# Two transformer blocks with attention, pooling, gated recurrence and feed-forward layers

A Trainium2 kernel in raw Bass, and a series of changes to it. Each change is traced through the code, then its result is given.

The kernel builds one step list per engine: each `Queue` records waits and instructions, and `play` emits them inside one `nc.Block()`. A `mark` returns a (semaphore, count) token; `Buf` and `Pair` keep the tokens of the last writer and the readers, `Ring` hands them out in turn, and later steps wait on those tokens. TensorE multiplies weights cut into hi and lo parts into four pairs of PSUM banks, ScalarE and VectorE evacuate them, GpSimd shares the arithmetic in SBUF, and SP issues the transfers. `x`, the attention output and one norm row are parked in DRAM between phases, each `Dma` object counting 16 per transfer. Where memory is handed from one phase to the next, `fence()` collects the last token of the four compute engines and the queues wait for it.

## The inputs

The reference program's inputs, by name, type and shape:

~~~text
x: float32 [1, 1024, 1024]
p: float32 [1, 1, 1024, 256]
norm_mix: float32 [1, 1024]
w_in: float32 [1, 1024, 4096]
w_pool: float32 [1, 4, 128, 128]
pool_scale: float32 [1, 512]
w_branch_a: float32 [1, 512, 1024]
w_branch_b: float32 [1, 512, 1024]
w_out: float32 [1, 1024, 1024]
norm_ffn: float32 [1, 1024]
w_ffn_gate: float32 [1, 1024, 2816]
w_ffn_up: float32 [1, 1024, 2816]
w_ffn_down: float32 [1, 2816, 1024]
norm_ple: float32 [1, 1024]
w_ple_gate: float32 [1, 1024, 1024]
w_ple_proj: float32 [1, 256, 1024]
norm_final: float32 [1024]
c_2: float32 [1, 1024]
w_ada_2: float32 [1, 1024, 6144]
b_ada_2: float32 [1, 6144]
pre_mix_g_2: float32 [1, 1024]
w_in_2: float32 [1, 1024, 2824]
ml_conv_w_2: float32 [1, 4, 1024]
ml_conv_b_2: float32 [1, 1024]
ml_i_b_2: float32 [1, 4]
ml_f_b_2: float32 [1, 4]
ml_norm_g_2: float32 [1, 4, 128]
attn_sinks_2: float32 [1, 8]
attn_norm_g_2: float32 [1, 512]
w_out_2: float32 [1, 1024, 1024]
post_mix_g_2: float32 [1, 1024]
pre_ffn_g_2: float32 [1, 1024]
w_up_2: float32 [1, 1024, 5632]
ffn_conv_w_2: float32 [1, 3, 5632]
ffn_conv_b_2: float32 [1, 5632]
w_down_2: float32 [1, 2816, 1024]
post_ffn_g_2: float32 [1, 1024]
~~~

## The kernel

This version passes the check below. Parts that the changes do not touch are left out, as marked.

~~~python
from contextlib import ExitStack
import numpy as np
import concourse.bass as bass
from concourse import mybir
F32 = mybir.dt.float32
F32R = mybir.dt.float32r
BF16 = mybir.dt.bfloat16
ACT = mybir.ActivationFunctionType
ALU = mybir.AluOpType
AX = mybir.AxisListType
P = 128
T = 1024
D = 1024
KD = D // P
NB = T // P
HALF = 512
NH = T // HALF
EPS = 1e-6
NEG = -1e30
D_POOL = 512
WINDOWS = (2, 4, 8, 16)
D_SB = 512
SB_DIM = 64
D_FF = 2816
KF = D_FF // P
PLE = 256
ML_H, ML_D = 4, 128
ML_CONV = 4
AT_H, AT_KV, AT_DIM = 8, 2, 64
FFN_CONV = 3
FFN_GROUP = 2
EXACT_FROM = 16.0
VEC = {}
# ... lines 34 to 44 left out
N_VEC = _columns()
CONST = {}
N_CONST = 0
# ... lines 48 to 51 left out
def constants():
    p, j = np.arange(P)[:, None], np.arange(P)[None, :]
    table = np.zeros((P, N_CONST), np.float32)
    def put(name, value):
        table[:, CONST[name]:CONST[name] + value.shape[1]] = value
# ... lines 57 to 76 left out
    rope = np.concatenate([np.tile(cos, (4, 1)), np.tile(sin, (4, 1))], axis=1)
    return table, np.ascontiguousarray(rope)
class Queue:
    def __init__(self, sem):
        self.sem, self.count, self.steps, self.passed = sem, 0, [], {}
    def wait(self, *tokens):
        for t in tokens:
            if t is None:
                continue
            if isinstance(t, list):
                self.wait(*t)
            elif self.passed.get(id(t[0]), 0) < t[1]:
                self.passed[id(t[0])] = t[1]
                self.steps.append(("wait", t[0], t[1]))
    def do(self, step, *tokens):
        self.wait(*tokens)
        self.steps.append(("do", step, None))
    def mark(self, step, *tokens):
        self.wait(*tokens)
        self.count += 1
        self.steps.append(("do", step, (self.sem, 1)))
        return (self.sem, self.count)
    def now(self):
        return (self.sem, self.count) if self.count else None
    def play(self, engine):
        for kind, a, b in self.steps:
            if kind == "wait":
                engine.wait_ge(a, b)
            else:
                made = a(engine)
                if b is not None:
                    made.then_inc(b[0], b[1])
class Buf:
    def __init__(self, ap, busy=None):
        self.ap, self.ready, self.busy = ap, [], list(busy or [])
    def written(self, *tokens):
        self.ready, self.busy = list(tokens), []
    def used(self, *tokens):
        self.busy += tokens
class Ring:
    def __init__(self, bufs):
        self.bufs, self.at = bufs, 0
    def take(self):
        b = self.bufs[self.at % len(self.bufs)]
        self.at += 1
        return b
def two_blocks(nc, io, stages=99):
    with ExitStack() as ctx:
        def sb_in(scope, name, shape, dt=F32):
            return scope.enter_context(nc.sbuf_tensor(name, shape, dt))
        def sb(name, shape, dt=F32):
            return sb_in(ctx, name, shape, dt)
        def sem(name):
            return ctx.enter_context(nc.semaphore(name))
# ... lines 131 to 135 left out
        class Dma:
            def __init__(self, name):
                self.sem, self.count = sem(name), 0
            def start(self, queue, out, in_, *tokens):
                queue.wait(*tokens)
                self.count += 16
                queue.steps.append(("do", lambda e: e.dma_start(out, in_), (self.sem, 16)))
                return (self.sem, self.count)
        def fence():
            return [q.now() for q in (act, dve, pe, pool) if q.now()]
        consts = sb("consts", [P, N_CONST])
# ... lines 147 to 159 left out
        psum_mem = ctx.enter_context(nc.psum_tensor("psum_mem", [P, 8, HALF], F32))
        tmps = Ring([Buf(tmp_mem[:, i, :]) for i in range(2)])
        banks = [Buf(psum_mem[:, b, :]) for b in range(8)]
        class Pair:
            def __init__(self, i):
                self.i = i
                self.ap = psum_mem[:, 2 * i:2 * i + 2, :].rearrange("p a b -> p (a b)")
            @property
            def busy(self):
                return banks[2 * self.i].busy + banks[2 * self.i + 1].busy
            def half(self, n):
                return psum_mem[:, 2 * self.i + n, :]
            def written(self, *tokens):
                for b in (2 * self.i, 2 * self.i + 1):
                    banks[b].written(*tokens)
            @property
            def ready(self):
                return banks[2 * self.i].ready
            def used(self, *tokens):
                for b in (2 * self.i, 2 * self.i + 1):
                    banks[b].used(*tokens)
        pairs = Ring([Pair(i) for i in range(4)])
        def const(name, n=P, rows=P):
            return consts[0:rows, CONST[name]:CONST[name] + n]
        def vec(name, i=0, n=1):
            return vecs[:, VEC[name] + i:VEC[name] + i + n]
        def load(dma, out, in_, *w):
            return dma.start(sync, out, in_, *w)
        def a_act(out, in_, func, *w, bias=0.0, scale=1.0):
            return act.mark(lambda e: e.activation(out, in_, func, bias=bias, scale=scale), *w)
        def a_copy(out, in_, *w):
            return act.mark(lambda e: e.copy(out, in_), *w)
        def v_copy(out, in_, *w):
            return dve.mark(lambda e: e.tensor_copy(out, in_), *w)
        def v_tt(out, a, b, op, *w):
            return dve.mark(lambda e: e.tensor_tensor(out, a, b, op), *w)
        def v_ts(out, a, s1, op0, *w, s2=None, op1=None):
            if op1 is None:
                return dve.mark(lambda e: e.tensor_scalar(out, a, s1, None, op0), *w)
            return dve.mark(lambda e: e.tensor_scalar(out, a, s1, s2, op0, op1), *w)
        def v_stt(out, a, s, b, op0, op1, *w):
            return dve.mark(lambda e: e.scalar_tensor_tensor(out=out, in0=a, scalar=s, in1=b, op0=op0, op1=op1), *w)
        def g_tt(out, a, b, op, *w):
            return pool.mark(lambda e: e.tensor_tensor(out, a, b, op), *w)
        def mm(out, lhsT, rhs, start, stop, *w):
            pe.do(lambda e: e.matmul(out, lhsT, rhs, start=start, stop=stop, skip_group_check=True), *w)
        def mm_mark(out, lhsT, rhs, start, stop, *w):
            return pe.mark(lambda e: e.matmul(out, lhsT, rhs, start=start, stop=stop, skip_group_check=True), *w)
        def transpose(out, in_, *w, rows=P):
            ident = consts[0:rows, CONST["ident"]:CONST["ident"] + rows]
            return pe.mark(lambda e: e.transpose(out, in_, ident), *w)
        def split(hi, lo, src, *w, bias=None):
            if bias is None:
                t_hi = a_copy(hi, src, *w)
                t_lo = v_tt(lo, src, hi.bitcast(F32), ALU.subtract, t_hi)
            else:
                t_hi = a_act(hi, src, ACT.Identity, *w, bias=bias)
                t_lo = v_stt(lo, src, bias, hi.bitcast(F32), ALU.add, ALU.subtract, t_hi)
            return [t_hi, t_lo]
# ... lines 219 to 263 left out
        class Weights:
            def __init__(self):
                self.raw = [Buf(w_raw[:, i, :]) for i in range(2)]
                self.dma = [Dma(f"w_load{i}") for i in range(2)]
                self.hi = [Buf(w_hi[:, i, :]) for i in range(2)]
                self.lo = [Buf(w_lo[:, i, :]) for i in range(2)]
                self.loaded = self.cut = self.taken = 0
# ... lines 271 to 278 left out
            def split(self):
                n, i = self.cut, self.cut % 2
                if n >= len(units):
                    return
                self.load()
                self.cut += 1
                width = units[n][1].shape[-1]
                raw, hi, lo = self.raw[i], self.hi[i], self.lo[i]
                t_hi = a_copy(hi.ap[:, 0:width], raw.ap[:, 0:width], raw.ready, hi.busy)
                t_lo = g_tt(lo.ap[:, 0:width], raw.ap[:, 0:width], hi.ap[:, 0:width].bitcast(F32), ALU.subtract,
                            t_hi, raw.ready, lo.busy)
                raw.used(t_hi, t_lo)
                hi.written(t_hi)
                lo.written(t_lo)
            def take(self, name):
                n, i = self.taken, self.taken % 2
                assert units[n][0] == name, (units[n][0], name)
                self.taken += 1
                while self.cut < self.taken:
                    self.split()
                return self.hi[i], self.lo[i]
            def ahead(self):
                while self.cut < min(self.taken + 1, len(units)):
                    self.split()
# ... lines 303 to 324 left out
        def one(name, rhs, blocks=tuple(range(KD)), unit=None):
            out = pairs.take()
            if unit is None:
                unit = weights.take(name)
                weights.ahead()
            for _ in project_steps(out, unit, blocks, rhs, out.busy):
                pass
            return out, out.ready[0]
        def two(names, rhs):
            outs, steps = [], []
            for name in names:
                out = pairs.take()
                outs.append(out)
                steps.append(project_steps(out, weights.take(name), tuple(range(KD)), rhs, out.busy))
            for _ in range(KD):
                for st in steps:
                    next(st)
            for st in steps:
                for _ in st:
                    pass
            weights.ahead()
            return [(out, out.ready[0]) for out in outs]
# ... lines 347 to 349 left out
        dma_x = [Dma(f"dma_x{k}") for k in range(KD)]
        out_dma = Dma("dma_out")
        dma_misc = Dma("dma_misc")
        t_ib = v_copy(ident_bf[:, :], const("ident"), t_const)
        t_cb = v_copy(causal_bf[:, :], const("causal_neg"), t_const)
        t_bb = v_copy(band_bf[:, :], const("band_neg", 2 * P), t_const)
        for q in (pe, act, dve, pool):
            q.wait(t_const, t_vec)
        pe.wait(t_ib, t_cb, t_bb)
        h_busy = [[] for _ in range(KD)]
        h_ready = [[] for _ in range(KD)]
        def h_rhs(ks=range(KD)):
            return [(h_hi[:, k, :], h_lo[:, k, :], h_ready[k]) for k in ks]
        def h_used(mark):
            for k in range(KD):
                h_busy[k].append(mark)
        class SquareSum:
            def __init__(self, row, on_pe=False):
                self.row, self.n, self.total = row, 0, None
                self.out = pairs.take() if on_pe else None
            def add(self, ap, ready, scale=1.0):
                row = self.row
                self.n += 1
                if self.n == 1 and not self.out:
                    self.total = t_sq = a_act(row.ap, ap, ACT.Square, ready, row.busy, scale=scale)
                    return t_sq
                t = tmps.take()
                t_sq = a_act(t.ap, ap, ACT.Square, ready, t.busy, scale=scale)
                t.written(t_sq)
                if self.out:
                    self.total = self.sum_partitions(self.out, t.ap, self.n == 1, self.n == KD, t_sq)
                    t.used(*self.total)
                    return t_sq
                else:
                    add = v_tt if self.n >= KD - 1 else g_tt
                    self.total = add(row.ap, row.ap, t.ap, ALU.add, self.total, t_sq)
                t.used(self.total)
                return t_sq
            def sum_partitions(self, out, ap, start, stop, *w):
                return [mm_mark(out.half(half), const("ones"), ap[:, half * HALF:(half + 1) * HALF], start, stop,
                                out.busy if start else None, *w) for half in range(NH)]
            def inverse(self, eps=EPS, total=None):
                row, total, out, square = self.row, total or self.total, self.out, tmps.take()
                act.do(lambda e: e.preload_act_table_set("natural_log_exp_and_others"))
                if not out:
                    out = pairs.take()
                    total = self.sum_partitions(out, row.ap, True, True, total)
                out.written(*total)
                eps_ap = eps_col[:, 0:1] if eps == EPS else eps_col[:, 1:2]
                marks, made = [], []
                for half in range(NH):
                    cols = slice(half * HALF, (half + 1) * HALF)
                    r, v, sq = row.ap[:, cols], out.half(half), square.ap[:, cols]
                    t = a_act(r, v, ACT.Ln, total[half], row.busy,
                              bias=eps_ap, scale=1.0 / D)
                    t_r = a_act(r, r, ACT.Exp, t, scale=-0.5)
                    t = a_act(sq, r, ACT.Square, t_r, square.busy, scale=(0.5 / D) ** 0.5)
                    t = v_stt(sq, v, D * eps, sq, ALU.add, ALU.mult, t)
                    marks.append(t)
                    made.append(dve.mark((lambda r, sq: lambda e: e.scalar_tensor_tensor(
                        out=r, in0=sq, scalar=1.5, in1=r, op0=ALU.subtract, op1=ALU.mult, reverse0=True))(r, sq), t))
                out.used(*marks)
                square.written(*marks)
                square.used(*made)
                row.written(*made)
        eps_col = sb("eps_col", [P, 2])
        t_eps = [dve.mark(lambda e: e.memset(eps_col[:, 0:1], EPS)),
                 dve.mark(lambda e: e.memset(eps_col[:, 1:2], EPS * EPS))]
        act.wait(t_eps)
        def scaled_to_h(k, c, g):
            t_hi = a_act(h_hi[:, k, :], c.ap, ACT.Copy, c.ready, h_busy[k], scale=g)
            t_lo = v_stt(h_lo[:, k, :], c.ap, g, h_hi[:, k, :].bitcast(F32), ALU.mult, ALU.subtract, t_hi,
                         h_busy[k])
            c.used(t_hi, t_lo)
            h_ready[k], h_busy[k] = [t_hi, t_lo], []
        def unscale(out, ps, *w, factor=1.0, rows=slice(0, P)):
            if factor == 1.0:
                t = v_tt(out, ps.ap[rows, :], norm_row.ap[rows, :], ALU.mult, norm_row.ready, *w)
            else:
                t = v_stt(out, ps.ap[rows, :], factor, norm_row.ap[rows, :], ALU.mult, ALU.mult, norm_row.ready, *w)
            norm_row.used(t)
            return t
        def normed_to_h(chunks, row, gains, shifts):
            for k, c in enumerate(chunks):
                t = tmps.take()
                t_h = v_stt(t.ap, c.ap, gains(k), row.ap, ALU.mult, ALU.mult, c.ready, row.ready, t.busy)
                c.used(t_h)
                t.written(t_h)
                made = split(h_hi[:, k, :], h_lo[:, k, :], t.ap, t_h, h_busy[k], bias=shifts(k))
                t.used(*made)
                h_ready[k], h_busy[k] = made, []
        def load_x(scope, name, source, busy):
            mem = sb_in(scope, name, [P, KD, T])
            chunks = []
            for k in range(KD):
                c = Buf(mem[:, k, :])
                c.written(load(dma_x[k], c.ap, source[k], busy))
                chunks.append(c)
            return chunks
        def finish(chunks):
            for k, c in enumerate(chunks):
                t = out_dma.start(sync, io["out"][k], c.ap, c.ready)
            sync.wait(t)
# ... lines 453 to 469 left out
        dve.wait(free)
        pool.wait(free)
        pads = [[Buf(sb_in(attn, f"q_pad{i}{par}", [P, T])[:, :]) for par in range(2)] for i in range(2)]
        k_feat = [Buf(sb_in(attn, f"k_feat{i}", [P, T])[:, :]) for i in range(2)]
        v_tok = [Buf(sb_in(attn, f"v_tok{i}", [P, T])[:, :]) for i in range(2)]
        pad_zero = []
        for side in pads:
            for par in range(2):
                other = slice(64, 128) if par == 0 else slice(0, 64)
                pad_zero.append(dve.mark((lambda o: lambda e: e.memset(o, 0.0))(side[par].ap[other, :])))
        pe.wait(pad_zero)
        proj_pair = Pair(3)
        def head_rows(par):
            return slice(64 * par, 64 * par + 64)
# ... lines 484 to 491 left out
        def take_k(j, ps, mark):
            k = k_feat[j % 2]
            t = unscale(k.ap, ps, mark, k.busy)
            ps.used(t)
            k.written(t)
# ... lines 497 to 581 left out
        def weigh(tile):
            n, z = tile["at"][5], tile["z"]
            a_t = tile["a"] = a_ring.take()
            t = a_act(a_t.ap[:, 0:n], z.ap[:, 0:n], ACT.Exp, z.ready, a_t.busy)
            z.used(t)
            a_t.written(t)
# ... lines 588 to 640 left out
        PAD = 16
# ... lines 642 to 695 left out
        for m in range(KD):
# ... lines 697 to 723 left out
            ps.used(t2)
            t3 = v_tt(merged[:, m, :], merged[:, m, :], g_b.ap, ALU.add, t, t2)
            g_b.used(t3)
            merged_ready.append(t3)
        merged_to_h(KD - 1)
        outer.close()
        free = fence()
        resident = ExitStack()
        x = load_x(resident, "x_block1", io["x"], free)
        total = SquareSum(norm_row)
        for m in range(KD):
            ps, mark = one("w_out", h_rhs())
            h_used(mark)
            t = v_tt(x[m].ap, x[m].ap, ps.ap, ALU.add, mark, x[m].ready)
            ps.used(t)
            x[m].written(t)
            x[m].used(total.add(x[m].ap, t))
        if stages == 1:
            finish(x)
            resident.close()
            return play(nc, sync, act, dve, pe, pool)
        for k in range(KD):
            scaled_to_h(k, x[k], vec("norm_ffn", k))
        def feed_forward(names, activate, add, start):
            with ExitStack() as s:
                hid_hi = [sb_in(s, f"hid_hi_{names[0]}{i}", [P, FFN_GROUP, T], F32R) for i in range(2)]
                hid_lo = [sb_in(s, f"hid_lo_{names[0]}{i}", [P, FFN_GROUP, T], F32R) for i in range(2)]
                free = fence()
                act.wait(free)
                dve.wait(free)
                ready = [[None] * FFN_GROUP for _ in range(2)]
                busy = [[], []]
                for g in range(n_groups + 1):
                    if g < n_groups:
                        side = g % 2
                        for i in range(FFN_GROUP):
                            t = activate(g * FFN_GROUP + i, start if g + i == 0 else None)
                            made = split(hid_hi[side][:, i, :], hid_lo[side][:, i, :], t.ap, t.ready, busy[side])
                            t.used(*made)
                            ready[side][i] = made
                    if g > 0:
                        side = (g - 1) % 2
                        rhs = [(hid_hi[side][:, i, :], hid_lo[side][:, i, :], ready[side][i])
                               for i in range(FFN_GROUP)]
                        for half in range(2):
                            unit = weights.take("w_down")
                            weights.ahead()
                            for mi in range(4):
                                m = 4 * half + mi
                                ps, mark = one("w_down", rhs, tuple(mi * FFN_GROUP + i for i in range(FFN_GROUP)), unit)
                                add(g - 1, m, ps, mark)
                        busy[side] = [mark]
# ... lines 776 to 856 left out
        def park(chunks, ks=range(KD)):
            done = []
            for k in ks:
                c = chunks[k]
                t = dma_x[k].start(sync, io["x_park"][k], c.ap, c.ready)
                c.used(t)
                done.append(t)
            return done
        parked = []
        ple_total = SquareSum(norm_row)
        feed_forward(("a",), gated_chunk_and_more, add_to_x, total.inverse)
        for _ in modulation:
            pass
        ada.close()
        t = v_stt(gain[:, 0:KD], mod[:, KD:2 * KD], 1.0, vec("pre_mix_g", 0, KD), ALU.add, ALU.mult, mod_ready)
        t = [v_tt(gain[:, 0:KD], gain[:, 0:KD], vec("norm_final", 0, KD), ALU.mult, t),
             v_tt(gain[:, KD:2 * KD], mod[:, 2 * KD:3 * KD], vec("post_mix_g", 0, KD), ALU.mult),
             v_stt(gain[:, 2 * KD:3 * KD], mod[:, 4 * KD:5 * KD], 1.0, vec("pre_ffn_g", 0, KD), ALU.add, ALU.mult),
             v_tt(gain[:, 3 * KD:4 * KD], mod[:, 5 * KD:6 * KD], vec("post_ffn_g", 0, KD), ALU.mult)]
        act.wait(t, mod_ready)
        dve.wait(t)
        if stages == 2:
            finish(x)
            resident.close()
            return play(nc, sync, act, dve, pe, pool)
        free = fence()
        dve.wait(free)
        act.wait(free)
        pool.wait(free)
        row2 = Buf(sb_in(ple, "norm_row2", [P, T])[:, :])
        plain_row = Buf(sb_in(ple, "plain_row", [P, T])[:, :])
        final_total, next_total = SquareSum(plain_row), SquareSum(row2)
        emb = [Buf(sb_in(ple, f"emb{i}", [P, T])[:, :]) for i in range(4)]
        for m in range(KD):
            if m % 4 == 0:
                unit = weights.take("w_pp")
                weights.ahead()
                for mi in range(4):
                    ps, mark = one("w_pp", rhs_p, (2 * mi, 2 * mi + 1), unit)
                    t = a_copy(emb[mi].ap, ps.ap, mark, emb[mi].busy)
                    ps.used(t)
                    emb[mi].written(t)
            if m == 0:
                ple_total.inverse()
            ps, mark = one("w_pg", h_rhs())
            h_used(mark)
            s = tmps.take()
            t = unscale(s.ap, ps, mark, s.busy)
            ps.used(t)
            t = a_act(s.ap, s.ap, ACT.Sigmoid, t)
            t = v_tt(s.ap, s.ap, emb[m % 4].ap, ALU.mult, t, emb[m % 4].ready)
            emb[m % 4].used(t)
            t2 = v_tt(x[m].ap, x[m].ap, s.ap, ALU.add, t, x[m].ready, x[m].busy)
            s.written(t)
            s.used(t2)
            x[m].written(t2)
            x[m].used(final_total.add(x[m].ap, t2), next_total.add(x[m].ap, t2, vec("norm_final", m)))
            parked += park(x, [m])
        if stages == 3:
            finish(x)
            ple.close()
            resident.close()
            return play(nc, sync, act, dve, pe, pool)
        t = v_stt(row2.ap, plain_row.ap, EPS, row2.ap, ALU.mult, ALU.add, final_total.total, next_total.total)
        plain_row.busy = [t]
        next_total.inverse(eps=EPS * EPS, total=t)
        normed_to_h(x, row2, lambda k: gain[:, k:k + 1], lambda k: mod[:, k:k + 1])
        first_at = two(("w_qk_at", "w_qk_at"), h_rhs())
        row_dma = Dma("row_dma")
        parked.append(row_dma.start(sync, io["row_park"], plain_row.ap, final_total.total))
        ple.close()
        resident.close()
        free = fence() + parked
        for q in (act, dve, pool):
            q.wait(free)
        ml = ExitStack()
# ... lines 933 to 1027 left out
        at_scale = AT_DIM ** -0.5
        free = fence()
        for q in (act, dve):
            q.wait(free)
        HG = AT_H // AT_KV
        prob = [[Buf(sb_in(at, f"prob{i}{h}", [P, 2 * P])[:, :]) for h in range(HG)] for i in range(2)]
        prob_t = Ring([Buf(sb_in(at, f"prob_t{i}", [P, 4 * P])[:, :]) for i in range(2)])
        o_tok = Ring([Buf(sb_in(at, f"o_tok{i}", [P, D_SB])[:, :]) for i in range(2)])
        o_out = Ring([Buf(sb_in(at, f"o_out{i}", [P, 4, P])[:, :, :]) for i in range(2)])
        sq_tok = Buf(sb_in(at, "sq_tok", [P, D_SB])[:, :])
        small_mem = sb_in(at, "at_small", [P, 2, 6, AT_H])
        smalls = [Buf(small_mem[:, i]) for i in range(2)]
        pt_banks, o_bank, turn_bank = Ring([banks[2], banks[3]]), banks[4], banks[5]
        o_dma = [Dma(f"o_dma{i}") for i in range(2)]
        o_parked = []
        def attend_scores(n, g):
            first = P if n == 0 else 0
            k0, width = (n - 1) * P + first, 2 * P - first
            sm = smalls[n % 2]
            hs = slice(g * HG, (g + 1) * HG)
            row_max, neg_max, row_sum, sink_e = (sm.ap[:, i, hs] for i in range(4))
            ts = []
            for hh in range(HG):
                h = g * HG + hh
                bank, off = banks[hh // 2], (hh % 2) * 2 * P
                pad = k_pad[g][h % 2]
                s_ap = bank.ap[:, off:off + width]
                mm(s_ap, q_at[h // 2].ap[:, n * P:(n + 1) * P], pad.ap[:, k0:k0 + width], True, False,
                   q_at[h // 2].ready, pad.ready, bank.busy if hh % 2 == 0 else None)
                mark = mm_mark(s_ap, ident_bf[:, :], band_bf[:, first:2 * P], False, True)
                if hh % 2:
                    bank.written(mark)
                    s3 = bank.ap.rearrange("p (a c) -> p a c", a=2)[:, :, 0:width]
                    t = dve.mark((lambda o, i: lambda e: e.tensor_reduce(o, i, AX.X, ALU.max))(
                        row_max[:, hh - 1:hh + 1], s3), mark, sm.busy)
                    bank.ready = [t]
                    ts.append(t)
            sinks = vec("sinks", g * HG, HG)
            t = v_stt(neg_max, row_max, at_scale, sinks, ALU.mult, ALU.max, ts)
            t_sk = v_tt(sink_e, sinks, neg_max, ALU.subtract, t)
            t_m = v_ts(neg_max, neg_max, -1.0, ALU.mult, t, t_sk)
            t_sk = a_act(sink_e, sink_e, ACT.Exp, t_sk)
            exps = [t_sk]
            for hh in range(HG):
                bank, off, pr = banks[hh // 2], (hh % 2) * 2 * P, prob[g][hh]
                t = act.mark((lambda o, i, b, a: lambda e: e.activation(o, i, ACT.Exp, bias=b, scale=at_scale,
                                                                         accum_out=a))(
                    pr.ap[:, 0:width], bank.ap[:, off:off + width], neg_max[:, hh:hh + 1], row_sum[:, hh:hh + 1]),
                    bank.ready, t_m, pr.busy)
                bank.used(t)
                pr.written(t)
                exps.append(t)
            return exps
# ... lines 1081 to 1126 left out
        def attend_out(n, o):
            out = o_out.take()
            for j in range(4):
                mark = transpose(turn_bank.ap[:, j * P:(j + 1) * P], o.ap[:, j * P:(j + 1) * P], o.ready,
                                 turn_bank.busy)
            o.used(mark)
            turn_bank.written(mark)
            ts = []
            for j in range(4):
                ts.append(v_ts(out.ap[:, j, :], turn_bank.ap[:, j * P:(j + 1) * P], vec("attn_norm_g", j),
                               ALU.mult, mark, out.busy))
            turn_bank.used(*ts)
            t = o_dma[n % 2].start(sync, io["o_park"].rearrange("j p t -> p j t")[:, :, n * P:(n + 1) * P], out.ap, ts)
            out.written(*ts)
            out.used(t)
            o_parked.append(t)
        act.do(lambda e: e.preload_act_table_set("natural_log_exp_and_others"))
        steps = [(n, g) for n in range(NB) for g in range(AT_KV)]
        exps = attend_scores(*steps[0])
        normed, waiting = None, []
        for i, (n, g) in enumerate(steps):
            waiting = (waiting if g else []) + exps
# ... lines 1149 to 1155 left out
                    attend_out(*normed)
                normed = (n, attend_norm(n, mark, waiting))
            next(filler, None)
            if i % 2:
                next(filler, None)
        attend_out(*normed)
        for _ in filler:
            pass
        at.close()
        free = fence() + o_parked[-2:]
        for q in (act, dve, pool):
            q.wait(free)
        q_ml = [Buf(sb_in(ml, f"q_ml{i}", [P, T])[:, :]) for i in range(ML_H)]
        k_ml = [Buf(sb_in(ml, f"k_ml{i}", [P, T])[:, :]) for i in range(ML_H)]
        conv = ExitStack()
        CP = ML_CONV - 1
        conv_in = Ring([Buf(sb_in(conv, f"conv_in{i}", [P, CP + T])[:, :]) for i in range(2)])
        for b in conv_in.bufs:
            b.zero = dve.mark((lambda o: lambda e: e.memset(o, 0.0))(b.ap[:, 0:CP]))
        def conv_taps(src, dst, taps, weight, bias, *w):
            t = v_ts(dst.ap, src.ap[:, 0:T], weight(0), ALU.mult, *w, s2=bias, op1=ALU.add)
            for i in range(1, taps):
                t = v_stt(dst.ap, src.ap[:, i:i + T], weight(i), dst.ap, ALU.mult, ALU.add, t)
            return t
        gate_e = sb_in(conv, "gate_e", [36, T])
# ... lines 1181 to 1184 left out
        def gate_steps():
            F = slice(32, 36)
# ... lines 1187 to 1201 left out
            I, NF, B, G, CM, M, W, X = (g_mem[:, i, :] for i in range(8))
# ... lines 1203 to 1216 left out
                                                        ALU.max, ALU.add), t, t0)
            dma_g.start(sync, io["chunk_m"][0], m_mem[:, 16:24], t)
            t = dma_g.start(sync, io["chunk_m"][1], m_mem[:, 17:25])
            yield
            dma_g.start(sync, g_small[:, 2:3], io["chunk_m"][0].rearrange("h (c o) -> (h c) o", o=1), t)
            t = dma_g.start(sync, g_small[:, 3:4], io["chunk_m"][1].rearrange("h (c o) -> (h c) o", o=1))
            yield
            m_old, m_new, end_b, shift_c, dec = (g_small[:, i:i + 1] for i in (2, 3, 1, 4, 5))
            t_M = v_ts(M, CM, m_old, ALU.max, t)
            t_m_dram = Dma("dma_m_rows").start(sync, io["m_rows"], M, t_M)
            t_w = a_act(W, M, ACT.Exp, t_M, bias=m_old, scale=-1.0)
            t = v_tt(NF, B, M, ALU.add, t_M)
            t_nm = a_act(NF, NF, ACT.Exp, t, scale=-1.0)
            t = v_tt(shift_c, end_b, m_new, ALU.subtract, t_M)
            t_ws = a_act(I, G, ACT.Exp, t, bias=shift_c)
            t_d = a_act(dec, shift_c, ACT.Exp, t, bias=m_old)
            t = dma_g.start(sync, io["decay_row"].rearrange("(r o) -> r o", o=1), dec, t_d)
            yield
            t_dec = dma_g.start(sync, decay[:, :], io["decay_row"].partition_broadcast(P), t)
            out = pairs.take()
            for i, (row, tok) in enumerate(((G, t_cm), (W, t_w), (NF, t_nm), (I, t_ws))):
                mark = transpose(out.ap[:, 32 * i:32 * i + 32], row, tok, out.busy, rows=32)
            out.written(mark)
            t_cols = v_copy(gate_cols[:, :, :].rearrange("p a b -> p (a b)"), out.ap[:, 0:128], mark)
# ... lines 1241 to 1243 left out
        for s in range(8):
# ... lines 1245 to 1249 left out
            next(gating, None)
            t1 = conv_taps(src, acc_, ML_CONV, lambda i: vec("ml_conv_w", 8 * i + s), vec("ml_conv_b", s),
                           t, src.zero, acc_.busy)
            src.written(t)
            src.used(t1)
            out = q_ml[s] if s < 4 else k_ml[s - 4]
            t = a_act(out.ap, acc_.ap, ACT.Silu, t1)
            acc_.written(t1)
            acc_.used(t)
            out.written(t)
        for _ in gating:
            pass
        for b in sig_o:
            b.written(a_act(b.ap, b.ap, ACT.Sigmoid, b.ready))
        for j in range(4):
            t = tmps.take()
            t_in = o_dma[j % 2].start(sync, t.ap, io["o_park"][j], t.busy, o_parked[-2:])
            made = split(h_hi[:, 4 + j, :], h_lo[:, 4 + j, :], t.ap, t_in, h_busy[4 + j])
            t.written(t_in)
            t.used(*made)
            h_ready[4 + j], h_busy[4 + j] = made, []
        conv.close()
        free = fence() + gate_tokens
        for q in (act, dve, pool):
            q.wait(free)
        state = Buf(sb_in(ml, "state", [P, ML_H, W1])[:, :, :])
        state.written(pool.mark(lambda e: e.memset(state.ap, 0.0)))
        def ring(name, shape, n=2):
            return Ring([Buf(sb_in(ml, f"{name}{i}", shape)[tuple(slice(None) for _ in shape)]) for i in range(n)])
# ... lines 1279 to 1292 left out
        def chunk_cols(kind, c, n):
            v = gate_cols[:, kind, :].rearrange("p (h c) -> p h c", c=NB)[:, :, c:c + 1]
            return v if n == 1 else v.to_broadcast([P, ML_H, n])
        def tokens_of(c):
            return slice(c * P, (c + 1) * P)
# ... lines 1298 to 1376 left out
            def as3(a):
                return a.unsqueeze(2)
# ... lines 1379 to 1422 left out
                d[c % 2] = chunk_weights(c + 2)
            sml, t = chunk_norm(c, num)
            if last:
                chunk_out(*last)
            last = (c, num, sml, t)
        chunk_out(*last)
        ml.close()
        for k in range(ML_H):
            h_ready[k], h_busy[k] = h_parts[k], []
        def normed_sum(y, x, total, done):
            total.inverse()
            for k in range(KD):
                e_tt = g_tt if k % 3 == 2 else v_tt
                t = e_tt(y[k].ap, y[k].ap, norm_row.ap, ALU.mult, y[k].ready, y[k].busy, norm_row.ready)
                norm_row.used(t)
                y[k].written(t)
                t = e_tt(x[k].ap, x[k].ap, y[k].ap, ALU.add, t, x[k].ready, x[k].busy)
                y[k].used(t)
                x[k].written(t)
                done(k)
        ys = ExitStack()
        free = fence()
        for q in (act, dve, pool):
            q.wait(free)
        y_mem = sb_in(ys, "y_mem", [P, KD, T])
        y = [Buf(y_mem[:, k, :]) for k in range(KD)]
        xs = ExitStack()
        next_row = Buf(sb_in(xs, "next_row", [P, T])[:, :])
        x = load_x(xs, "x_mid", io["x_park"], free + parked)
        plain_row = Buf(sb_in(xs, "plain_row_back", [P, T])[:, :])
        t_row = row_dma.start(sync, plain_row.ap, io["row_park"], free, parked)
        total = SquareSum(norm_row)
        order = (4, 5, 6, 7, 0, 1, 2, 3)
        for m in range(KD):
            ps, mark = one("w_out2", h_rhs(order), order)
            h_used(mark)
            t_sq = total.add(ps.ap, mark)
            t = act.mark((lambda o, i, g: lambda e: e.activation(o, i, ACT.Copy, scale=g))(
                y[m].ap, ps.ap, gain[:, KD + m:KD + m + 1]), mark)
            ps.used(t_sq, t)
            y[m].written(t)
            if m == 0:
                SquareSum(plain_row).inverse(total=t_row)
            t = v_stt(x[m].ap, x[m].ap, vec("norm_final", m), plain_row.ap, ALU.mult, ALU.mult,
                      x[m].ready, plain_row.ready)
            x[m].written(t)
        next_total = SquareSum(next_row, on_pe=True)
        normed_sum(y, x, total, lambda k: x[k].used(next_total.add(x[k].ap, x[k].ready)))
        if stages == 5:
            finish(x)
            xs.close()
            ys.close()
            return play(nc, sync, act, dve, pe, pool)
        next_total.inverse()
        normed_to_h(x, next_row, lambda k: gain[:, 2 * KD + k:2 * KD + k + 1],
                    lambda k: mod[:, 3 * KD + k:3 * KD + k + 1])
        first_ffn = two(("w_gate2", "w_up2"), h_rhs())
        parked = park(x)
        xs.close()
        ff = ExitStack()
        free = fence() + parked
        act.wait(free)
        dve.wait(free)
        FP = FFN_CONV - 1
# ... lines 1487 to 1490 left out
        def convolved_chunk(i, start):
            outs = []
            for n, (name, c, ring_) in enumerate((("w_gate2", i, tmps), ("w_up2", KF + i, val))):
# ... lines 1494 to 1503 left out
                if name == "w_gate2":
                    t1 = a_act(dst.ap, dst.ap, ACT.Gelu_apprx_tanh, t1)
                    dst.written(t1)
                outs.append(dst)
            a, b = outs
# ... lines 1509 to 1511 left out
            return a
        def add_to_y(g, m, ps, mark):
            if g == 0:
                t = a_copy(y[m].ap, ps.ap, mark, y[m].busy, y[m].ready)
            else:
                t = v_tt(y[m].ap, y[m].ap, ps.ap, ALU.add, mark, y[m].ready)
            ps.used(t)
            y[m].written(t)
            if g == n_groups - 1:
                t_sq = total.add(y[m].ap, t)
                y[m].written(act.mark((lambda o, g_: lambda e: e.activation(o, o, ACT.Copy, scale=g_))(
                    y[m].ap, gain[:, 3 * KD + m:3 * KD + m + 1]), t, t_sq))
        total = SquareSum(norm_row)
        feed_forward(("b",), convolved_chunk, add_to_y, None)
        ff.close()
        xs = ExitStack()
        x = load_x(xs, "x_last", io["x_park"], fence() + parked)
        done = []
        normed_sum(y, x, total,
                   lambda k: done.append(out_dma.start(sync, io["out"][k], x[k].ap, x[k].ready)))
        sync.wait(done[-1])
        xs.close()
        ys.close()
        return play(nc, sync, act, dve, pe, pool)
def play(nc, sync, act, dve, pe, pool):
    with nc.Block() as block:
        @block.sync
        def _(e):
            sync.play(e)
        @block.scalar
        def _(e):
            act.play(e)
        @block.vector
        def _(e):
            dve.play(e)
        @block.tensor
        def _(e):
            pe.play(e)
        @block.gpsimd
        def _(e):
            pool.play(e)
def stripes(w, first=0, last=None, k=KD, m=1):
    w = w[:, first:last]
    kk, mm_ = w.shape[0] // (P * k), w.shape[1] // (P * m)
    w = w.reshape(kk, k, P, mm_, m, P).transpose(0, 3, 2, 4, 1, 5)
    return np.ascontiguousarray(w.reshape(kk * mm_, P, m * k * P))
def columns(v):
    return v.reshape(-1, P).T
# ... lines 1560 to 1585 left out
    def put(name, value, rows=P):
        vecs[0:rows, VEC[name]:VEC[name] + value.shape[1]] = value
# ... lines 1588 to 1593 left out
        put(name, columns(a[key].reshape(-1)))
    vecs[0:4, VEC["gate_b"]] = a["ml_i_b_2"][0]
    vecs[32:36, VEC["gate_b"]] = a["ml_f_b_2"][0]
    put("sinks", np.broadcast_to(a["attn_sinks_2"], (P, AT_H)))
    out["vecs"] = vecs
    out["consts"], out["rope"] = constants()
    return out
SCRATCH = {"row_park": (P, T), "o_park": (4, P, T), "x_park": (KD, P, T), "gate_i": (4, T), "gate_f": (4, T), "chunk_end": (2, 32), "chunk_m": (2, 4, 8),
           "m_rows": (32, P), "decay_row": (32,)}
def build(nc, arrays, **kw):
    io = {}
    for name, v in arrays.items():
        io[name] = nc.dram_tensor(f"in_{name}", v.shape, F32, kind="ExternalInput").ap()
    for name, shape in SCRATCH.items():
        io[name] = nc.dram_tensor(name, shape, F32, kind="Internal").ap()
    io["out"] = nc.dram_tensor("out_dram", (KD, P, T), F32, kind="ExternalOutput").ap()
    two_blocks(nc, io, **kw)
def kernel(**inputs):
    import concourse.bacc as bacc
    from concourse.bass_utils import run_bass_kernel_spmd
    nc = bacc.Bacc("TRN2", target_bir_lowering=False, num_devices=1)
    arrays = layout({k: np.asarray(v) for k, v in inputs.items()})
    build(nc, arrays)
    r = run_bass_kernel_spmd(nc, [{f"in_{k}": v for k, v in arrays.items()}], core_ids=[0])
    return np.ascontiguousarray(r.results[0]["out_dram"].reshape(D, T).T)[None]
~~~

## The check

Each version is built for the chip and then run in the instruction-level simulator with its race detector on. The run must end, and the outputs must be finite and agree with the reference within bounds. A version can fail by a data race (a PSUM bank conflict among them), a semaphore race, a deadlock, NaN or inf, wrong values, a read of memory that it has not written, or a refusal by the build. The simulator fills memory that was never written with NaN and refuses most reads of bytes that still belong to an earlier tile.

## Change 1, to the kernel above

This one passes the check and is taken as given; a later change starts from it.

~~~diff
--- before.py
+++ after.py
@@ -875,10 +875,6 @@
              v_tt(gain[:, 3 * KD:4 * KD], mod[:, 5 * KD:6 * KD], vec("post_ffn_g", 0, KD), ALU.mult)]
         act.wait(t, mod_ready)
         dve.wait(t)
-        if stages == 2:
-            finish(x)
-            resident.close()
-            return play(nc, sync, act, dve, pe, pool)
         free = fence()
         dve.wait(free)
         act.wait(free)
~~~

## Change 2, on top of change 1

~~~diff
--- before.py
+++ after.py
@@ -370,48 +370,28 @@
             def add(self, ap, ready, scale=1.0):
                 row = self.row
                 self.n += 1
-                if self.n == 1 and not self.out:
+                if self.n == 1:
                     self.total = t_sq = a_act(row.ap, ap, ACT.Square, ready, row.busy, scale=scale)
-                    return t_sq
-                t = tmps.take()
-                t_sq = a_act(t.ap, ap, ACT.Square, ready, t.busy, scale=scale)
-                t.written(t_sq)
-                if self.out:
-                    self.total = self.sum_partitions(self.out, t.ap, self.n == 1, self.n == KD, t_sq)
-                    t.used(*self.total)
-                    return t_sq
                 else:
+                    t = tmps.take()
+                    t_sq = a_act(t.ap, ap, ACT.Square, ready, t.busy, scale=scale)
                     add = v_tt if self.n >= KD - 1 else g_tt
                     self.total = add(row.ap, row.ap, t.ap, ALU.add, self.total, t_sq)
-                t.used(self.total)
+                    t.written(t_sq)
+                    t.used(self.total)
                 return t_sq
-            def sum_partitions(self, out, ap, start, stop, *w):
-                return [mm_mark(out.half(half), const("ones"), ap[:, half * HALF:(half + 1) * HALF], start, stop,
-                                out.busy if start else None, *w) for half in range(NH)]
-            def inverse(self, eps=EPS, total=None):
-                row, total, out, square = self.row, total or self.total, self.out, tmps.take()
-                act.do(lambda e: e.preload_act_table_set("natural_log_exp_and_others"))
-                if not out:
-                    out = pairs.take()
-                    total = self.sum_partitions(out, row.ap, True, True, total)
-                out.written(*total)
-                eps_ap = eps_col[:, 0:1] if eps == EPS else eps_col[:, 1:2]
-                marks, made = [], []
+            def inverse(self, eps=None, total=None):
+                row, total = self.row, total or self.total
+                out = pairs.take()
+                mark = None
                 for half in range(NH):
                     cols = slice(half * HALF, (half + 1) * HALF)
-                    r, v, sq = row.ap[:, cols], out.half(half), square.ap[:, cols]
-                    t = a_act(r, v, ACT.Ln, total[half], row.busy,
-                              bias=eps_ap, scale=1.0 / D)
-                    t_r = a_act(r, r, ACT.Exp, t, scale=-0.5)
-                    t = a_act(sq, r, ACT.Square, t_r, square.busy, scale=(0.5 / D) ** 0.5)
-                    t = v_stt(sq, v, D * eps, sq, ALU.add, ALU.mult, t)
-                    marks.append(t)
-                    made.append(dve.mark((lambda r, sq: lambda e: e.scalar_tensor_tensor(
-                        out=r, in0=sq, scalar=1.5, in1=r, op0=ALU.subtract, op1=ALU.mult, reverse0=True))(r, sq), t))
-                out.used(*marks)
-                square.written(*marks)
-                square.used(*made)
-                row.written(*made)
+                    mark = mm_mark(out.half(half), const("ones"), row.ap[:, cols], True, True, total, out.busy)
+                out.written(mark)
+                t_std = a_act(row.ap, out.ap, ACT.Sqrt, mark, bias=eps or eps_col[:, 0:1], scale=1.0 / D)
+                out.used(t_std)
+                t_inv = dve.mark(lambda e: e.reciprocal(row.ap, row.ap), t_std)
+                row.written(t_inv)
         eps_col = sb("eps_col", [P, 2])
         t_eps = [dve.mark(lambda e: e.memset(eps_col[:, 0:1], EPS)),
                  dve.mark(lambda e: e.memset(eps_col[:, 1:2], EPS * EPS))]
@@ -738,10 +718,6 @@
             ps.used(t)
             x[m].written(t)
             x[m].used(total.add(x[m].ap, t))
-        if stages == 1:
-            finish(x)
-            resident.close()
-            return play(nc, sync, act, dve, pe, pool)
         for k in range(KD):
             scaled_to_h(k, x[k], vec("norm_ffn", k))
         def feed_forward(names, activate, add, start):
@@ -875,6 +851,10 @@
              v_tt(gain[:, 3 * KD:4 * KD], mod[:, 5 * KD:6 * KD], vec("post_ffn_g", 0, KD), ALU.mult)]
         act.wait(t, mod_ready)
         dve.wait(t)
+        if stages == 2:
+            finish(x)
+            resident.close()
+            return play(nc, sync, act, dve, pe, pool)
         free = fence()
         dve.wait(free)
         act.wait(free)
~~~

The change makes `SquareSum` always accumulate in `row`, computes `inverse` by `ACT.Sqrt` and `reciprocal`, removes the `stages == 1` exit and adds a `stages == 2` exit. Two things are to be checked: whether `bias=eps or eps_col[:, 0:1]` gives a buildable, correct bias for every caller, including `eps=EPS * EPS`, and whether the tokens in `add` and `inverse` order every access to `row`, `tmps` and the PSUM pair.

The printed calls pass no `eps` except `next_total.inverse(eps=EPS * EPS, total=t)`. `None` selects `eps_col[:, 0:1]`, which holds 1e-6. The float 1e-12 is non-zero, so `eps or eps_col[:, 0:1]` keeps it as an immediate. The Trainium skill's ScalarE page lets an ACTIVATE take its bias as an immediate or a per-partition pointer, so both forms are legal and carry the right value.

In `add`, square 1 writes `row` after `row.busy`. Squares 2 to 8 fill a `tmps` slot after `t.busy`, and every sum waits for `self.total` and `t_sq`, one chain across Pool and DVE; `t.used(self.total)` guards the slot. In `inverse` both matmuls wait for `total` and `out.busy`. `mark` belongs to the second, and the TensorE page says matmuls complete in program order, so it covers both halves. `ACT.Sqrt` waits for `mark` before it overwrites `row`, `reciprocal` waits for `t_std`, and `out.used(t_std)` holds the pair. The pair that `on_pe=True` still takes is no longer written through `self.out`. The `stages` exits are false at 99.

Verdict: it passes the check.

Result: the version passed the check.

## Change 3, on top of change 2

~~~diff
--- before.py
+++ after.py
@@ -364,9 +364,8 @@
             for k in range(KD):
                 h_busy[k].append(mark)
         class SquareSum:
-            def __init__(self, row, on_pe=False):
+            def __init__(self, row):
                 self.row, self.n, self.total = row, 0, None
-                self.out = pairs.take() if on_pe else None
             def add(self, ap, ready, scale=1.0):
                 row = self.row
                 self.n += 1
@@ -718,6 +717,10 @@
             ps.used(t)
             x[m].written(t)
             x[m].used(total.add(x[m].ap, t))
+        if stages == 1:
+            finish(x)
+            resident.close()
+            return play(nc, sync, act, dve, pe, pool)
         for k in range(KD):
             scaled_to_h(k, x[k], vec("norm_ffn", k))
         def feed_forward(names, activate, add, start):
@@ -895,7 +898,7 @@
             return play(nc, sync, act, dve, pe, pool)
         t = v_stt(row2.ap, plain_row.ap, EPS, row2.ap, ALU.mult, ALU.add, final_total.total, next_total.total)
         plain_row.busy = [t]
-        next_total.inverse(eps=EPS * EPS, total=t)
+        next_total.inverse(eps=eps_col[:, 1:2], total=t)
         normed_to_h(x, row2, lambda k: gain[:, k:k + 1], lambda k: mod[:, k:k + 1])
         first_at = two(("w_qk_at", "w_qk_at"), h_rhs())
         row_dma = Dma("row_dma")
@@ -1014,7 +1017,7 @@
         small_mem = sb_in(at, "at_small", [P, 2, 6, AT_H])
         smalls = [Buf(small_mem[:, i]) for i in range(2)]
         pt_banks, o_bank, turn_bank = Ring([banks[2], banks[3]]), banks[4], banks[5]
-        o_dma = [Dma(f"o_dma{i}") for i in range(2)]
+        o_dma = Dma("o_dma")
         o_parked = []
         def attend_scores(n, g):
             first = P if n == 0 else 0
@@ -1112,7 +1115,7 @@
                 ts.append(v_ts(out.ap[:, j, :], turn_bank.ap[:, j * P:(j + 1) * P], vec("attn_norm_g", j),
                                ALU.mult, mark, out.busy))
             turn_bank.used(*ts)
-            t = o_dma[n % 2].start(sync, io["o_park"].rearrange("j p t -> p j t")[:, :, n * P:(n + 1) * P], out.ap, ts)
+            t = o_dma.start(sync, io["o_park"].rearrange("j p t -> p j t")[:, :, n * P:(n + 1) * P], out.ap, ts)
             out.written(*ts)
             out.used(t)
             o_parked.append(t)
@@ -1138,7 +1141,7 @@
         for _ in filler:
             pass
         at.close()
-        free = fence() + o_parked[-2:]
+        free = fence() + o_parked[-1:]
         for q in (act, dve, pool):
             q.wait(free)
         q_ml = [Buf(sb_in(ml, f"q_ml{i}", [P, T])[:, :]) for i in range(ML_H)]
@@ -1199,7 +1202,7 @@
             yield
             m_old, m_new, end_b, shift_c, dec = (g_small[:, i:i + 1] for i in (2, 3, 1, 4, 5))
             t_M = v_ts(M, CM, m_old, ALU.max, t)
-            t_m_dram = Dma("dma_m_rows").start(sync, io["m_rows"], M, t_M)
+            t_m_dram = dma_g.start(sync, io["m_rows"], M, t_M)
             t_w = a_act(W, M, ACT.Exp, t_M, bias=m_old, scale=-1.0)
             t = v_tt(NF, B, M, ALU.add, t_M)
             t_nm = a_act(NF, NF, ACT.Exp, t, scale=-1.0)
@@ -1239,7 +1242,7 @@
             b.written(a_act(b.ap, b.ap, ACT.Sigmoid, b.ready))
         for j in range(4):
             t = tmps.take()
-            t_in = o_dma[j % 2].start(sync, t.ap, io["o_park"][j], t.busy, o_parked[-2:])
+            t_in = o_dma.start(sync, t.ap, io["o_park"][j], t.busy, o_parked[-1:])
             made = split(h_hi[:, 4 + j, :], h_lo[:, 4 + j, :], t.ap, t_in, h_busy[4 + j])
             t.written(t_in)
             t.used(*made)
@@ -1405,16 +1408,18 @@
         ml.close()
         for k in range(ML_H):
             h_ready[k], h_busy[k] = h_parts[k], []
-        def normed_sum(y, x, total, done):
+        def normed_sum(y, x, g0, total, done):
             total.inverse()
             for k in range(KD):
-                e_tt = g_tt if k % 3 == 2 else v_tt
-                t = e_tt(y[k].ap, y[k].ap, norm_row.ap, ALU.mult, y[k].ready, y[k].busy, norm_row.ready)
-                norm_row.used(t)
-                y[k].written(t)
-                t = e_tt(x[k].ap, x[k].ap, y[k].ap, ALU.add, t, x[k].ready, x[k].busy)
-                y[k].used(t)
-                x[k].written(t)
+                t = tmps.take()
+                t1 = v_stt(t.ap, y[k].ap, gain[:, g0 + k:g0 + k + 1], norm_row.ap, ALU.mult, ALU.mult,
+                           y[k].ready, norm_row.ready, t.busy)
+                norm_row.used(t1)
+                add = g_tt if k % 3 == 2 else v_tt
+                t2 = add(x[k].ap, x[k].ap, t.ap, ALU.add, t1, x[k].ready, x[k].busy)
+                t.written(t1)
+                t.used(t2)
+                x[k].written(t2)
                 done(k)
         ys = ExitStack()
         free = fence()
@@ -1432,18 +1437,17 @@
         for m in range(KD):
             ps, mark = one("w_out2", h_rhs(order), order)
             h_used(mark)
-            t_sq = total.add(ps.ap, mark)
-            t = act.mark((lambda o, i, g: lambda e: e.activation(o, i, ACT.Copy, scale=g))(
-                y[m].ap, ps.ap, gain[:, KD + m:KD + m + 1]), mark)
-            ps.used(t_sq, t)
+            t = a_copy(y[m].ap, ps.ap, mark)
+            ps.used(t)
             y[m].written(t)
+            y[m].used(total.add(y[m].ap, t))
             if m == 0:
                 SquareSum(plain_row).inverse(total=t_row)
             t = v_stt(x[m].ap, x[m].ap, vec("norm_final", m), plain_row.ap, ALU.mult, ALU.mult,
                       x[m].ready, plain_row.ready)
             x[m].written(t)
-        next_total = SquareSum(next_row, on_pe=True)
-        normed_sum(y, x, total, lambda k: x[k].used(next_total.add(x[k].ap, x[k].ready)))
+        next_total = SquareSum(next_row)
+        normed_sum(y, x, KD, total, lambda k: x[k].used(next_total.add(x[k].ap, x[k].ready)))
         if stages == 5:
             finish(x)
             xs.close()
@@ -1494,18 +1498,16 @@
             ps.used(t)
             y[m].written(t)
             if g == n_groups - 1:
-                t_sq = total.add(y[m].ap, t)
-                y[m].written(act.mark((lambda o, g_: lambda e: e.activation(o, o, ACT.Copy, scale=g_))(
-                    y[m].ap, gain[:, 3 * KD + m:3 * KD + m + 1]), t, t_sq))
+                y[m].used(total.add(y[m].ap, t))
         total = SquareSum(norm_row)
         feed_forward(("b",), convolved_chunk, add_to_y, None)
         ff.close()
         xs = ExitStack()
         x = load_x(xs, "x_last", io["x_park"], fence() + parked)
         done = []
-        normed_sum(y, x, total,
+        normed_sum(y, x, 3 * KD, total,
                    lambda k: done.append(out_dma.start(sync, io["out"][k], x[k].ap, x[k].ready)))
-        sync.wait(done[-1])
+        sync.wait(done)
         xs.close()
         ys.close()
         return play(nc, sync, act, dve, pe, pool)
~~~

The change merges the `o_dma` pair into one semaphore, moves the `m_rows` store onto `dma_g`, applies `gain` inside `normed_sum`, and waits on all of `done`. Two things are to be checked: whether each awaited `o_dma` or `dma_g` count proves its own transfer landed while others are in flight, and whether `add_to_y` overwrites `y` only after `normed_sum` has read it.

`o_out` has two buffers, so `attend_out` for n = 7 reuses the one filled at n = 5. Its DVE `v_ts` steps wait on `out.busy`, the token of store 5: six starts of 16 on the one `o_dma`, 96. Store 6 brings the total to 112, and `sync` issues it after `ts` of n = 6, which, of the `o_dma` counts, had waited for no more than store 4's 80. No printed line makes store 5 land before store 6 starts. The Trainium skill's DMA page says a later transfer's early engine completions can fill an earlier one's count on a shared semaphore. So 96 may be 80 plus parts of both, and `v_ts` can overwrite `out.ap` while store 5 reads it. On `dma_g`, SP awaits the decay store's token, whose count includes `m_rows`.

`normed_sum` reads `y` in DVE marks, and `act.wait(free)` in `feed_forward` covers them before `add_to_y` copies, so that place holds. `sync.wait(done)` awaits 16 to 112 after all eight starts, a second fault, but at the kernel's end, long after attention.

Verdict: it fails with a semaphore race.

Result: the version failed with a semaphore race.

~~~text
SemaphoreRace: DVE (I-5518) waits for semaphore $124 o_dma >= 96, which can be met by SP (I-680) (incremented it to 96) and also by SP (I-685) (incremented it to 112): on hardware the wait may pass after either.
~~~

## Change 4, on top of change 2

~~~diff
--- before.py
+++ after.py
@@ -364,9 +364,8 @@
             for k in range(KD):
                 h_busy[k].append(mark)
         class SquareSum:
-            def __init__(self, row, on_pe=False):
+            def __init__(self, row):
                 self.row, self.n, self.total = row, 0, None
-                self.out = pairs.take() if on_pe else None
             def add(self, ap, ready, scale=1.0):
                 row = self.row
                 self.n += 1
@@ -718,6 +717,10 @@
             ps.used(t)
             x[m].written(t)
             x[m].used(total.add(x[m].ap, t))
+        if stages == 1:
+            finish(x)
+            resident.close()
+            return play(nc, sync, act, dve, pe, pool)
         for k in range(KD):
             scaled_to_h(k, x[k], vec("norm_ffn", k))
         def feed_forward(names, activate, add, start):
@@ -895,7 +898,7 @@
             return play(nc, sync, act, dve, pe, pool)
         t = v_stt(row2.ap, plain_row.ap, EPS, row2.ap, ALU.mult, ALU.add, final_total.total, next_total.total)
         plain_row.busy = [t]
-        next_total.inverse(eps=EPS * EPS, total=t)
+        next_total.inverse(eps=eps_col[:, 1:2], total=t)
         normed_to_h(x, row2, lambda k: gain[:, k:k + 1], lambda k: mod[:, k:k + 1])
         first_at = two(("w_qk_at", "w_qk_at"), h_rhs())
         row_dma = Dma("row_dma")
@@ -1014,7 +1017,7 @@
         small_mem = sb_in(at, "at_small", [P, 2, 6, AT_H])
         smalls = [Buf(small_mem[:, i]) for i in range(2)]
         pt_banks, o_bank, turn_bank = Ring([banks[2], banks[3]]), banks[4], banks[5]
-        o_dma = [Dma(f"o_dma{i}") for i in range(2)]
+        o_dma = Dma("o_dma")
         o_parked = []
         def attend_scores(n, g):
             first = P if n == 0 else 0
@@ -1112,7 +1115,7 @@
                 ts.append(v_ts(out.ap[:, j, :], turn_bank.ap[:, j * P:(j + 1) * P], vec("attn_norm_g", j),
                                ALU.mult, mark, out.busy))
             turn_bank.used(*ts)
-            t = o_dma[n % 2].start(sync, io["o_park"].rearrange("j p t -> p j t")[:, :, n * P:(n + 1) * P], out.ap, ts)
+            t = o_dma.start(sync, io["o_park"].rearrange("j p t -> p j t")[:, :, n * P:(n + 1) * P], out.ap, ts)
             out.written(*ts)
             out.used(t)
             o_parked.append(t)
@@ -1199,7 +1202,7 @@
             yield
             m_old, m_new, end_b, shift_c, dec = (g_small[:, i:i + 1] for i in (2, 3, 1, 4, 5))
             t_M = v_ts(M, CM, m_old, ALU.max, t)
-            t_m_dram = Dma("dma_m_rows").start(sync, io["m_rows"], M, t_M)
+            t_m_dram = dma_g.start(sync, io["m_rows"], M, t_M)
             t_w = a_act(W, M, ACT.Exp, t_M, bias=m_old, scale=-1.0)
             t = v_tt(NF, B, M, ALU.add, t_M)
             t_nm = a_act(NF, NF, ACT.Exp, t, scale=-1.0)
@@ -1239,7 +1242,7 @@
             b.written(a_act(b.ap, b.ap, ACT.Sigmoid, b.ready))
         for j in range(4):
             t = tmps.take()
-            t_in = o_dma[j % 2].start(sync, t.ap, io["o_park"][j], t.busy, o_parked[-2:])
+            t_in = o_dma.start(sync, t.ap, io["o_park"][j], t.busy, o_parked[-1:])
             made = split(h_hi[:, 4 + j, :], h_lo[:, 4 + j, :], t.ap, t_in, h_busy[4 + j])
             t.written(t_in)
             t.used(*made)
@@ -1405,16 +1408,18 @@
         ml.close()
         for k in range(ML_H):
             h_ready[k], h_busy[k] = h_parts[k], []
-        def normed_sum(y, x, total, done):
+        def normed_sum(y, x, g0, total, done):
             total.inverse()
             for k in range(KD):
-                e_tt = g_tt if k % 3 == 2 else v_tt
-                t = e_tt(y[k].ap, y[k].ap, norm_row.ap, ALU.mult, y[k].ready, y[k].busy, norm_row.ready)
-                norm_row.used(t)
-                y[k].written(t)
-                t = e_tt(x[k].ap, x[k].ap, y[k].ap, ALU.add, t, x[k].ready, x[k].busy)
-                y[k].used(t)
-                x[k].written(t)
+                t = tmps.take()
+                t1 = v_stt(t.ap, y[k].ap, gain[:, g0 + k:g0 + k + 1], norm_row.ap, ALU.mult, ALU.mult,
+                           y[k].ready, norm_row.ready, t.busy)
+                norm_row.used(t1)
+                add = g_tt if k % 3 == 2 else v_tt
+                t2 = add(x[k].ap, x[k].ap, t.ap, ALU.add, t1, x[k].ready, x[k].busy)
+                t.written(t1)
+                t.used(t2)
+                x[k].written(t2)
                 done(k)
         ys = ExitStack()
         free = fence()
@@ -1432,18 +1437,17 @@
         for m in range(KD):
             ps, mark = one("w_out2", h_rhs(order), order)
             h_used(mark)
-            t_sq = total.add(ps.ap, mark)
-            t = act.mark((lambda o, i, g: lambda e: e.activation(o, i, ACT.Copy, scale=g))(
-                y[m].ap, ps.ap, gain[:, KD + m:KD + m + 1]), mark)
-            ps.used(t_sq, t)
+            t = a_copy(y[m].ap, ps.ap, mark)
+            ps.used(t)
             y[m].written(t)
+            y[m].used(total.add(y[m].ap, t))
             if m == 0:
                 SquareSum(plain_row).inverse(total=t_row)
             t = v_stt(x[m].ap, x[m].ap, vec("norm_final", m), plain_row.ap, ALU.mult, ALU.mult,
                       x[m].ready, plain_row.ready)
             x[m].written(t)
-        next_total = SquareSum(next_row, on_pe=True)
-        normed_sum(y, x, total, lambda k: x[k].used(next_total.add(x[k].ap, x[k].ready)))
+        next_total = SquareSum(next_row)
+        normed_sum(y, x, KD, total, lambda k: x[k].used(next_total.add(x[k].ap, x[k].ready)))
         if stages == 5:
             finish(x)
             xs.close()
@@ -1494,18 +1498,16 @@
             ps.used(t)
             y[m].written(t)
             if g == n_groups - 1:
-                t_sq = total.add(y[m].ap, t)
-                y[m].written(act.mark((lambda o, g_: lambda e: e.activation(o, o, ACT.Copy, scale=g_))(
-                    y[m].ap, gain[:, 3 * KD + m:3 * KD + m + 1]), t, t_sq))
+                y[m].used(total.add(y[m].ap, t))
         total = SquareSum(norm_row)
         feed_forward(("b",), convolved_chunk, add_to_y, None)
         ff.close()
         xs = ExitStack()
         x = load_x(xs, "x_last", io["x_park"], fence() + parked)
         done = []
-        normed_sum(y, x, total,
+        normed_sum(y, x, 3 * KD, total,
                    lambda k: done.append(out_dma.start(sync, io["out"][k], x[k].ap, x[k].ready)))
-        sync.wait(done[-1])
+        sync.wait(done)
         xs.close()
         ys.close()
         return play(nc, sync, act, dve, pe, pool)
~~~

The change uses one `o_dma` semaphore, keeping the `o_parked[-2:]` fence, stores `m_rows` through `dma_g`, moves `gain` into `normed_sum`, and waits on all of `done`. Two things are to be checked: whether each awaited `o_dma` or `dma_g` count is reached only once its transfer has landed, and whether each `y[k]` is scaled by its `gain` column exactly once.

Eight calls of `attend_out` start eight stores on the single `o_dma`, raising it to 16, 32 and so on to 128. `o_out` alternates two buffers, so, counting calls from 0, call 7 waits in DVE for call 5's token, 96. By then call 6's store may be in flight; with store 5 it takes the count to 80 + 32 = 112. That store's only tokens are `ts` of call 6, and those steps waited for store 4, not store 5. Each store adds 1 per finished engine, in no order between stores, so sixteen completions drawn from stores 5 and 6 together reach 96. DVE may then rewrite the buffer under store 5. The fence on `o_parked[-2:]` awaits 112 with store 7 issued, the same fault, but only after call 7. In the printed lines `dma_g` holds: SP awaits the decay store's count, which includes `m_rows`.

Both ACT copies with `scale` from `gain` are gone. `normed_sum` multiplies once by `gain[:, g0 + k:g0 + k + 1]`, with `g0` = `KD` and then `3 * KD`, so the scaling is right. `sync.wait(done)` also awaits partial counts, later still.

Verdict: it fails with a semaphore race.

Result: the version failed with a semaphore race.

~~~text
SemaphoreRace: DVE (I-5519) waits for semaphore $124 o_dma >= 96, which can be met by SP (I-680) (incremented it to 96) and also by SP (I-685) (incremented it to 112): on hardware the wait may pass after either.
~~~

## Change 5, on top of change 2

~~~diff
--- before.py
+++ after.py
@@ -364,9 +364,8 @@
             for k in range(KD):
                 h_busy[k].append(mark)
         class SquareSum:
-            def __init__(self, row, on_pe=False):
+            def __init__(self, row):
                 self.row, self.n, self.total = row, 0, None
-                self.out = pairs.take() if on_pe else None
             def add(self, ap, ready, scale=1.0):
                 row = self.row
                 self.n += 1
@@ -718,6 +717,10 @@
             ps.used(t)
             x[m].written(t)
             x[m].used(total.add(x[m].ap, t))
+        if stages == 1:
+            finish(x)
+            resident.close()
+            return play(nc, sync, act, dve, pe, pool)
         for k in range(KD):
             scaled_to_h(k, x[k], vec("norm_ffn", k))
         def feed_forward(names, activate, add, start):
@@ -888,14 +891,9 @@
             x[m].written(t2)
             x[m].used(final_total.add(x[m].ap, t2), next_total.add(x[m].ap, t2, vec("norm_final", m)))
             parked += park(x, [m])
-        if stages == 3:
-            finish(x)
-            ple.close()
-            resident.close()
-            return play(nc, sync, act, dve, pe, pool)
         t = v_stt(row2.ap, plain_row.ap, EPS, row2.ap, ALU.mult, ALU.add, final_total.total, next_total.total)
         plain_row.busy = [t]
-        next_total.inverse(eps=EPS * EPS, total=t)
+        next_total.inverse(eps=eps_col[:, 1:2], total=t)
         normed_to_h(x, row2, lambda k: gain[:, k:k + 1], lambda k: mod[:, k:k + 1])
         first_at = two(("w_qk_at", "w_qk_at"), h_rhs())
         row_dma = Dma("row_dma")
@@ -1405,16 +1403,18 @@
         ml.close()
         for k in range(ML_H):
             h_ready[k], h_busy[k] = h_parts[k], []
-        def normed_sum(y, x, total, done):
+        def normed_sum(y, x, g0, total, done):
             total.inverse()
             for k in range(KD):
-                e_tt = g_tt if k % 3 == 2 else v_tt
-                t = e_tt(y[k].ap, y[k].ap, norm_row.ap, ALU.mult, y[k].ready, y[k].busy, norm_row.ready)
-                norm_row.used(t)
-                y[k].written(t)
-                t = e_tt(x[k].ap, x[k].ap, y[k].ap, ALU.add, t, x[k].ready, x[k].busy)
-                y[k].used(t)
-                x[k].written(t)
+                t = tmps.take()
+                t1 = v_stt(t.ap, y[k].ap, gain[:, g0 + k:g0 + k + 1], norm_row.ap, ALU.mult, ALU.mult,
+                           y[k].ready, norm_row.ready, t.busy)
+                norm_row.used(t1)
+                add = g_tt if k % 3 == 2 else v_tt
+                t2 = add(x[k].ap, x[k].ap, t.ap, ALU.add, t1, x[k].ready, x[k].busy)
+                t.written(t1)
+                t.used(t2)
+                x[k].written(t2)
                 done(k)
         ys = ExitStack()
         free = fence()
@@ -1432,18 +1432,17 @@
         for m in range(KD):
             ps, mark = one("w_out2", h_rhs(order), order)
             h_used(mark)
-            t_sq = total.add(ps.ap, mark)
-            t = act.mark((lambda o, i, g: lambda e: e.activation(o, i, ACT.Copy, scale=g))(
-                y[m].ap, ps.ap, gain[:, KD + m:KD + m + 1]), mark)
-            ps.used(t_sq, t)
+            t = a_copy(y[m].ap, ps.ap, mark)
+            ps.used(t)
             y[m].written(t)
+            y[m].used(total.add(y[m].ap, t))
             if m == 0:
                 SquareSum(plain_row).inverse(total=t_row)
             t = v_stt(x[m].ap, x[m].ap, vec("norm_final", m), plain_row.ap, ALU.mult, ALU.mult,
                       x[m].ready, plain_row.ready)
             x[m].written(t)
-        next_total = SquareSum(next_row, on_pe=True)
-        normed_sum(y, x, total, lambda k: x[k].used(next_total.add(x[k].ap, x[k].ready)))
+        next_total = SquareSum(next_row)
+        normed_sum(y, x, KD, total, lambda k: x[k].used(next_total.add(x[k].ap, x[k].ready)))
         if stages == 5:
             finish(x)
             xs.close()
@@ -1494,18 +1493,16 @@
             ps.used(t)
             y[m].written(t)
             if g == n_groups - 1:
-                t_sq = total.add(y[m].ap, t)
-                y[m].written(act.mark((lambda o, g_: lambda e: e.activation(o, o, ACT.Copy, scale=g_))(
-                    y[m].ap, gain[:, 3 * KD + m:3 * KD + m + 1]), t, t_sq))
+                y[m].used(total.add(y[m].ap, t))
         total = SquareSum(norm_row)
         feed_forward(("b",), convolved_chunk, add_to_y, None)
         ff.close()
         xs = ExitStack()
         x = load_x(xs, "x_last", io["x_park"], fence() + parked)
         done = []
-        normed_sum(y, x, total,
+        normed_sum(y, x, 3 * KD, total,
                    lambda k: done.append(out_dma.start(sync, io["out"][k], x[k].ap, x[k].ready)))
-        sync.wait(done[-1])
+        sync.wait(done)
         xs.close()
         ys.close()
         return play(nc, sync, act, dve, pe, pool)
@@ -1583,7 +1580,7 @@
     for name, shape in SCRATCH.items():
         io[name] = nc.dram_tensor(name, shape, F32, kind="Internal").ap()
     io["out"] = nc.dram_tensor("out_dram", (KD, P, T), F32, kind="ExternalOutput").ap()
-    two_blocks(nc, io, **kw)
+    two_blocks(nc, io)
 def kernel(**inputs):
     import concourse.bacc as bacc
     from concourse.bass_utils import run_bass_kernel_spmd
~~~

The change applies `gain` inside `normed_sum` through `tmps`, passes an `eps_col` column to `inverse`, waits on all of `done`, edits the `stages` exits, and drops `**kw` from the `two_blocks` call. Two things are to be checked: whether `add_to_y` overwrites `y` only after `normed_sum` has read it, and whether each `out_dma` count in `done` is safe to await with later transfers in flight.

`normed_sum` reads `y[k]` in `t1`, a DVE mark, and never calls `y[k].used(t1)`. `add_to_y` rewrites `y[m]` on ACT by `a_copy` when `g == 0`. Before that, `feed_forward` runs `free = fence()` and `act.wait(free)`; `fence` returns `q.now()` of `dve`, a count past all eight `t1`. The ACT queue therefore reaches the copy only after every read, and this place holds.

The last `normed_sum` starts eight stores on `out_dma`, with tokens 16, 32 and so on to 128, and none waits for another. `sync.wait(done)` comes after all eight and expands the list into eight waits, the first for 16. Each store spans 128 partitions and posts 1 per engine on 16 engines, and completions of different stores are not ordered. The count 16 can come from store 0, from store 7, or from a mixture, so that wait does not identify its store; the waits up to 112 share this. On a chip nothing is harmed, since 128 = 8 × 16 is awaited last and needs every store. The detector's rule is broken at the wait for 16.

Verdict: it fails with a semaphore race.

Result: the version failed with a semaphore race.

~~~text
SemaphoreRace: SP (I-1056) waits for semaphore $117 dma_out >= 16, which can be met by SP (I-1037) (incremented it to 16) and also by SP (I-1051) (incremented it to 128): on hardware the wait may pass after either.
~~~
